# A change to a kernel

A Trainium2 kernel in raw Bass. Each change is traced through the code before it is run; then its result is given, and at the end why.

## The inputs

From the reference program:

~~~python
D_MODEL = 1024
BATCH = 1
SEQ = 512
DEPTH = 2
GRID_W = 64
CTX_LEN = 256
N_MIXERS = 2
N_LAYERS_A = (DEPTH + N_MIXERS - 1) // N_MIXERS
N_LAYERS_B = DEPTH // N_MIXERS
N_MOD = 6
NORM_EPS = 1e-6
CHUNK = 128
GMLP_WIDTH = 2 * D_MODEL
GMLP_GROUP_CH = 128
GMLP_GROUPS = GMLP_WIDTH // GMLP_GROUP_CH
LN_EPS = 1e-5
RWKV_HEAD = 64
RWKV_HEADS = D_MODEL // RWKV_HEAD
DECAY_LORA = 64
AAA_LORA = 64
GATE_LORA = 160
GN_EPS = 64e-5
N_DIR = 2
N_GROUPS = 4
EXPERTS_PER_GROUP = 8
N_EXPERTS = N_GROUPS * EXPERTS_PER_GROUP
EXPERT_HIDDEN = 512
TOP_K = 2
MOE_BLOCK = 128
HEAD_DIM = 64
BLOCK = 128
A_HEADS = 8
A_KV_HEADS = 2
A_WINDOW = 128
B_HEADS = 8
B_CONFIGS = ((128, 1), (512, 4), (2048, 16))
NUM_BUCKETS = 32
MAX_DISTANCE = 2048
C_HEADS = 16
C_Q_RANK = 256
C_KV_RANK = 128
C_NOPE = 64
C_ROPE = 32
C_V = 64
ROPE_THETA = 10000.0
EPS = 1e-6
A_WIDTH = A_HEADS * HEAD_DIM
A_KV_WIDTH = A_KV_HEADS * HEAD_DIM
B_WIDTH = B_HEADS * HEAD_DIM
AB_WIDTH = A_WIDTH + B_WIDTH
def setup_inputs(seed=0):
    out = dict(first_inputs(seed))
    for name, value in second_inputs(seed + 1).items():
        if name != "x":
            out[name + "_2"] = value
    return out
def setup_inputs(seed=0):
    import zlib
    import numpy as np
    out = dict(_drawn_inputs(seed))
    spreads = {}
    factors = {'ga_b_in': 4.689,
     'ga_ln_g': 3.171,
     'ga_ln_b': 8.0,
     'ga_b_out': 4.057,
     'rw_w1': 6.46,
     'rw_w2': 7.443,
     'rw_a1': 2.755,
     'rw_k_k': 2.849,
     'rw_ln_g': 2.81,
     'rw_ln_b': 8.0,
     'moe_b_grp': 4.407,
     'moe_b_exp': 7.235,
     'norm_w_2': 8.0,
     'ab_sinks_2': 8.0,
     'c_q_norm_2': 8.0,
     'c_kv_norm_2': 8.0,
     'final_norm_2': 2.817}
    for name, (base, spread) in spreads.items():
        noise = np.random.default_rng([zlib.crc32(name.encode()), seed]).standard_normal(out[name].shape)
        drawn = base * np.exp(spread * noise) if base else spread * noise
        out[name] = jnp.asarray(drawn.astype(out[name].dtype))
    for name, factor in factors.items():
        out[name] = (out[name] * factor).astype(out[name].dtype)
    return out
~~~

## The kernel

This version passes the check below. Parts that the changes do not touch are left out, as marked.

~~~python
from contextlib import ExitStack, contextmanager
import numpy as np
import concourse.bass as bass
from concourse import mybir
P = 128
F32 = mybir.dt.float32
I32 = mybir.dt.int32
U32 = mybir.dt.uint32
ALU = mybir.AluOpType
ACT = mybir.ActivationFunctionType
AX = mybir.AxisListType.X
D = 1024
KD = D // P
T = 512
TC = 256
NT = T // P
NTA = (T + TC) // P
# ... lines 18 to 22 left out
HALF = 512
ROWS = 32
CAP = 3 * ROWS
@contextmanager
def signals(nc, names, soft=None):
    soft = soft or {}
    with ExitStack() as held:
        sems = [soft[n] if n in soft else held.enter_context(nc.semaphore(n)) for n in names.split()]
        hard = [s for n, s in zip(names.split(), sems) if n not in soft]
        yield sems
        with nc.Block() as block:
            @block.sync
            def _(sp):
                for s in hard:
                    sp.sem_clear(s)
            if len(hard) < len(sems):
                @block.gpsimd
                def _(pool):
                    pool.dma_reset()
                    for n in names.split():
                        if n in soft:
                            pool.sem_clear(soft[n])
# ... lines 45 to 55 left out
    return bass.AP(tensor=ap.tensor, offset=ap.offset + offset, ap=[[0, parts], [1, n]])
# ... lines 57 to 65 left out
    return side_by_side({"ident": i == j, "before": i < j, "ones": np.ones((P, P)), "iota": np.tile(np.arange(P), (P, 1)),
                         "caps": np.tile(CAP + ROWS * np.arange(21), (P, 1)), "tokens": i[:, :NTA] + P * j[:, :NTA]})
def scan_constants():
    i, j = np.meshgrid(np.arange(P), np.arange(P), indexing="ij")
    at, to = np.meshgrid(np.arange(P) % CHUNK, np.arange(CHUNK), indexing="ij")
# ... lines 71 to 76 left out
    while size <= CHUNK:
        quarter = (at // size == to // size) & (at % size >= size // 2) & (to % size < size // 2)
        turned = (at // size == to // size) & (to % size >= size // 2) & (at % size < size // 2)
# ... lines 80 to 84 left out
CHUNK = 64
# ... lines 86 to 90 left out
class Core:
    def __init__(self, nc, held, ins):
        self.nc, self.ins = nc, ins
        sb = lambda name, shape, dt=F32: held.enter_context(nc.sbuf_tensor(name, shape, dt))
        self.x = sb("x_tokens", [P, NTA, D])
        self.const = sb("const_cols", [P, CONST.shape[1]])
        self.ps = held.enter_context(nc.psum_tensor("banks", [P, 8, HALF], F32))
        self.calls = 0
        self.soft = {n: held.enter_context(nc.semaphore(n)) for n in
                     "cols_in params_in pos_in x_in x_in0 x_in1 y_out y_out0 y_out1 back_in0 back_in1".split()}
        self.y_rows = nc.dram_tensor("y_rows", [E * CAP + blocks_beyond(NTA) * ROWS, D], F32, kind="Internal").ap()
        self.mods = nc.dram_tensor("mods", [2, 2, NMOD, D], F32, kind="Internal").ap()
    def c(self, name, parts=P):
        at, n = WHERE[name]
        return self.const[0:parts, at:at + n]
# ... lines 106 to 110 left out
    return bass.AP(tensor=ins["ada_b"].tensor, offset=ins["ada_b"].offset + (layer * NMOD + m0) * D + j * QW, ap=[[0, 2], [D, m1 - m0], [1, QW]])
def load_start(core, c_cols):
    nc, ins = core.nc, core.ins
    FIRST = 2
    with ExitStack() as held:
        sb = lambda name, shape, dt=F32: held.enter_context(nc.sbuf_tensor(name, shape, dt))
# ... lines 117 to 120 left out
        sems = held.enter_context(signals(nc, "c_in const_in x_loaded silu_done c_turned c_ready cleared bias_in w_in0 w_in1 product added scaled stored dve_chain"))
# ... lines 122 to 177 left out
def norm_turn(core, tiles, gains, shifts, eps, hT, keep=None, loads=None, router=None):
# ... lines 179 to 182 left out
    tag = core.calls
    srcs = list({name(row): row for row in gains + shifts if row is not None}.values())
    place = {name(row): k for k, row in enumerate(srcs)}
# ... lines 186 to 193 stand in the diff
        spread_in, squared, rooted, rstd_ready, scaled, h_ready, turned, moved_low, moved_high, chain_s, act_s = sems
        if keep is not None:
            keep, kept = keep
        with nc.Block() as block:
            @block.sync
            def _(sp):
                for k, (ap, at) in enumerate(srcs):
# ... lines 201 to 206 stand in the diff
                for j, t in enumerate(tiles):
                    chain(act.activation(junk[:, :], core.x[:, t, :], ACT.Square, accum_out=ss[:, j:j + 1]))
                act.sem_inc(squared, 1)
                act.wait_ge(rooted, 1)
                act.activation(rs[:, :], ss[:, :], ACT.Sqrt).then_inc(rstd_ready, 1)
# ... lines 212 to 218 stand in the diff
            @block.vector
            def _(dve):
                chain = Chain(dve, chain_s)
# ... lines 222 to 224 left out
                chain(dve.reciprocal(rs[:, :], rs[:, :]))
                dve.wait_ge(spread_in, 16 * len(srcs))
                def evacuate(j):
                    dve.wait_ge(turned, 2 * j + 1)
# ... lines 229 to 243 stand in the diff
                evacuate(n - 1)
            @block.tensor
            def _(pe):
                def logits(j):
                    wr, router_in = router
                    if j == 0:
                        pe.wait_ge(router_in, 64)
# ... lines 251 to 253 left out
                    for k in range(KD):
                        pe.matmul(core.ps[:, LOGITS, t * ROUTER:(t + 1) * ROUTER], hT[:, k, t * P:(t + 1) * P], wr[:, k, :], start=k == 0, stop=k == KD - 1)
                for j in range(n):
                    pe.wait_ge(h_ready, j + 1)
                    if j >= 2:
                        pe.wait_ge(moved_low, j - 1)
                        pe.wait_ge(moved_high, j - 1)
# ... lines 261 to 267 stand in the diff
                if router is not None:
                    logits(n - 1)
def mod_row(core, layer, stream, m):
    return (core.mods, ((layer * 2 + stream) * NMOD + m) * D)
def gmlp(core, hT, c_cols):
# ... lines 273 to 279 left out
    with ExitStack() as held:
        sb = lambda name, shape, dt=F32: held.enter_context(nc.sbuf_tensor(name, shape, dt))
# ... lines 282 to 295 left out
        REST = [(0, m) for m in range(2, NMOD)] + [(1, m) for m in range(NMOD)]
        WS_BANKS = (6, 7, 0, 1)
        SLOTS, UNIT, BEGIN = 4, 2, 2
# ... lines 299 to 306 left out
        sems = held.enter_context(signals(nc, "consts_in ln_g_in ln_b_in cols_in w0_in w1_in v_sum v_biased v_done u_sum u_done ws_turned ws_ready dve_chain varied rooted zeros_set y_cleared mod_cleared mod_bias_in ada_in0 ada_in1 ada_in2 ada_in3 ada_used mod_added mod_scaled mod_stored", core.soft))
# ... lines 308 to 314 left out
        with nc.Block() as block:
            @block.sync
            def _(sp):
# ... lines 318 to 323 left out
                def load_ada(u):
                    layer, m = REST[u // (KD // UNIT)]
# ... lines 326 to 342 left out
                for layer, m0, n0, n1 in ((0, 2, 0, NMOD - 2), (1, 0, NMOD - 2, len(REST))):
                    for j in range(STRIPS):
                        sp.dma_start(core.mods[layer][:, m0:NMOD, j * QW:(j + 1) * QW], mod[strip_rows(j), n0:n1, :]).then_inc(mod_stored, 16)
# ... lines 346 to 351 left out
            def _(pool):
# ... lines 353 to 356 left out
                beyond = core.y_rows[E * CAP:, :].rearrange("r (q c) -> (r q) c", c=HALF // 2).rearrange("(n p) c -> p n c", p=P)
                pool.dma_start(beyond, zeros[:, :].unsqueeze(1).to_broadcast([P, beyond.shape[1], HALF // 2])).then_inc(y_cleared, 16)
                pool.wait_ge(y_cleared, 16)
            @block.tensor
            def _(pe):
# ... lines 362 to 385 left out
                for g in range(KW):
                    pe.transpose(core.ps[:, WS_BANKS[g // 4], (g % 4) * P:(g % 4 + 1) * P], ws[:, g, :], core.c("ident")).then_inc(ws_turned, 1)
# ... lines 388 to 478 left out
        sems = held.enter_context(signals(nc, "mixed multiplied wo_in0 wo_in1 out_sum added rows_in dve_chain2"))
# ... lines 480 to 536 left out
                        last.then_inc(out_sum, 1)
E = 32
EG = 8
NG = 4
# ... lines 541 to 546 stand in the diff
    tl = nt * P
    nb = E + blocks_beyond(nt) + 1
    with ExitStack() as held:
# ... lines 550 to 556 stand in the diff
        home = sb("row_of_choice", [P, 2, nt], U32)
        beyond = sb("blocks_beyond", [P, blocks_beyond(nt) + 2], I32)
        xb = sb("x_rows_beyond", [ROWS, D])
        gate_src = ins["moe_w_gate"][layer].rearrange("e (k p) f -> e p k f", p=P)
        up_src = ins["moe_w_up"][layer].rearrange("e (k p) f -> e p k f", p=P)
# ... lines 562 to 570 stand in the diff
                sp.dma_start(wr[:, :, NG:], ins["moe_w_exp"][layer].rearrange("(k p) n -> p k n", p=P)).then_inc(router_in, 16)
# ... lines 572 to 588 stand in the diff
    with ExitStack() as held:
        sb = lambda name, shape, dt=F32: held.enter_context(nc.sbuf_tensor(f"{name}_{layer}", shape, dt))
        logits = sb("router_logits", [P, nt, ROUTER])
# ... lines 592 to 609 left out
        s = held.enter_context(signals(nc, "dve_chain shifted exp_done second exp2_done chosen placed spread tabled"))
        chain_s, shifted, exp_done, second, exp2_done, chosen, placed, spread, tabled = s
        iota, caps, tokens = core.c("iota"), core.c("caps"), core.c("tokens")
        per = lambda ap, n: ap.unsqueeze(2).to_broadcast([P, nt, n])
        over = lambda ap, n: ap.unsqueeze(1).to_broadcast([P, nt, n])
        flat = lambda ap: ap.rearrange("p a t -> p (a t)")
# ... lines 616 to 623 stand in the diff
                sums = core.ps[:, 1, 0:(nt + 1) * E].rearrange("p (t e) -> p t e", e=E)
                pe.matmul(core.ps[:, 1, 0:(nt + 1) * E], core.c("before"), both[:, :, :].rearrange("p t e -> p (t e)"), start=True, stop=False)
                for u in range(nt):
                    last = pe.matmul(sums[:, u + 1:, :], core.c("ones"), both[:, u, :].unsqueeze(1).to_broadcast([P, nt - u, E]), start=False, stop=u == nt - 1)
                last.then_inc(placed, 1)
                pe.wait_ge(spread, 1)
                for n in range(2 * nt):
                    last = pe.matmul(core.ps[0:CAP, 2, 0:nb], lane_hot[:, n, :], token_at[:, n, :], start=n == 0, stop=n == 2 * nt - 1)
# ... lines 632 to 639 left out
            def _(dve):
# ... lines 641 to 679 left out
                where, moved, blk, first, got, row = (slot[:, n, :] for n in range(6))
# ... lines 681 to 698 left out
                last.then_inc(spread, 1)
                dve.tensor_tensor(owner[:, :, :], whole.unsqueeze(1).to_broadcast([P, nbb + 1, E]), iota[:, 0:nbb + 1].unsqueeze(2).to_broadcast([P, nbb + 1, E]), ALU.is_le)
                dve.scalar_tensor_tensor(back[:, :], got, float(-E), first, ALU.add, ALU.mult)
                dve.tensor_copy(beyond[:, 0:1], whole[:, E - 1:E])
                do(dve.scalar_tensor_tensor(row, got, float(CAP), row, ALU.mult, ALU.add))
                dve.tensor_reduce(owners[:, :], owner[:, :, :], AX, ALU.add)
                do(dve.scalar_tensor_tensor(row, back[:, :], float(ROWS - CAP), row, ALU.mult, ALU.add))
                dve.tensor_copy(flat(home[:, :, :]), row)
# ... lines 707 to 713 stand in the diff
    GROUPS, QUARTERS = CAP // ROWS, P // ROWS
    FQ, DQ = F // QUARTERS, D // QUARTERS
    y_blocks = y_rows[0:E * CAP, :].rearrange("(b g l) (q c) -> b q l g c", g=GROUPS, l=ROWS, q=QUARTERS)
    with ExitStack() as held:
        sb = lambda name, shape, dt=F32: held.enter_context(nc.sbuf_tensor(f"{name}_{layer}", shape, dt))
# ... lines 719 to 722 left out
        hT = sb("hidden_turned", [P, GROUPS, P])
        ys = sb("y_out_rows", [P, 2, GROUPS, DQ])
        s = held.enter_context(signals(nc, "x_in0 x_in1 x_turned x_low x_high gu_sum silu_done h_ready h_turned hT_ready y_sum y_low y_high y_out0 y_out1 x_in", core.soft))
        x_in0, x_in1, x_turned, x_low, x_high, gu_sum, silu_done, h_ready, h_turned, hT_ready, y_sum, y_low, y_high, y_out0, y_out1, x_beyond = s
        x_in, y_out = [x_in0, x_in1], [y_out0, y_out1]
        strip = lambda j: slice(ROWS * j, ROWS * (j + 1))
        with nc.Block() as block:
            @block.sync
# ... lines 731 to 745 stand in the diff
            def _(pool):
                def gather(e):
                    pool.indirect_dma_start(xs[:, e % 2, :], None, h_rows, bass.IndirectOffsetOnAxis(ap=index[0:CAP, e:e + 1].bitcast(U32), axis=0)).then_inc(x_in[e % 2], 16)
                gather(0)
                gather(1)
                for e in range(E):
# ... lines 752 to 759 left out
                    if e + 2 == E:
                        pool.indirect_dma_start(xb[:, :], None, h_rows, bass.IndirectOffsetOnAxis(ap=index[0:ROWS, E:E + 1].bitcast(U32), axis=0)).then_inc(x_beyond, 16)
# ... lines 762 to 765 left out
            def _(pe):
                def turn_x(e):
# ... lines 768 to 771 left out
                    for k in range(KD):
                        last = pe.transpose(ps[:, X_LOW + k // 4, (k % 4) * CAP:(k % 4 + 1) * CAP], xs[:, e % 2, k * P:(k + 1) * P], core.c("ident", CAP)[:, 0:CAP])
                    last.then_inc(x_turned, 1)
                def gate_up(e, g):
                    if e:
                        pe.wait_ge(h_ready, GROUPS * (e - 1) + g + 1)
# ... lines 778 to 784 stand in the diff
                    if e or g:
                        pe.wait_ge(hT_ready, GROUPS * e + g)
                    pe.transpose(ps[:, H, g * P:(g + 1) * P], h[:, g, :], core.c("ident")).then_inc(h_turned, 1)
                def down(e, g):
                    pe.wait_ge(hT_ready, GROUPS * e + g + 1)
# ... lines 790 to 793 left out
                    for k in range(KF):
                        for j in range(QUARTERS):
                            last = pe.matmul(ps[strip(j), Y + g // 2, (g % 2) * DQ:(g % 2 + 1) * DQ], hT[:, g, strip(k)], wd[:, e % 2, k, j * DQ:(j + 1) * DQ],
                                             start=k == 0, stop=k == KF - 1)
                    if g:
                        last.then_inc(y_sum, 1)
                turn_x(0)
                for e in range(E):
# ... lines 802 to 809 stand in the diff
                    gate_up(e, 2)
                    turn_h(e, 1)
                    if e + 1 < E:
                        turn_x(e + 1)
                    turn_h(e, 2)
                    pe.wait_ge(down_in[r], 16 * (e // 2 + 1))
                    for g in range(GROUPS):
                        down(e, g)
            @block.scalar
            def _(act):
                def move_x(e):
                    act.wait_ge(x_turned, e + 1)
                    if e >= 2:
                        act.wait_ge(gu_sum, GROUPS * (e - 1))
                    act.activation(xT[:, e % 2, 4:8, :].rearrange("p k c -> p (k c)"), ps[:, X_HIGH, 0:4 * CAP], ACT.Copy).then_inc(x_high, 1)
                move_x(0)
                for e in range(E):
                    for g in range(GROUPS):
                        act.wait_ge(gu_sum, GROUPS * e + g + 1)
                        if e:
                            act.wait_ge(h_ready, GROUPS * (e - 1) + g + 1)
                        act.activation(sg[:, g, :], ps[:, GU + g, 0:FQ], ACT.Silu).then_inc(silu_done, 1)
# ... lines 832 to 838 left out
            def _(dve):
                def move_x(e):
                    dve.wait_ge(x_turned, e + 1)
                    if e >= 2:
                        dve.wait_ge(gu_sum, GROUPS * (e - 1))
                    dve.tensor_copy(xT[:, e % 2, 0:4, :].rearrange("p k c -> p (k c)"), ps[:, X_LOW, 0:4 * CAP]).then_inc(x_low, 1)
                def hidden(e, g):
                    dve.wait_ge(silu_done, GROUPS * e + g + 1)
                    if e:
                        dve.wait_ge(h_turned, GROUPS * (e - 1) + g + 1)
                    dve.tensor_tensor(h[:, g, :], sg[:, g, :], ps[:, GU + g, FQ:2 * FQ], ALU.mult).then_inc(h_ready, 1)
                def move_h(e, g):
                    dve.wait_ge(h_turned, GROUPS * e + g + 1)
# ... lines 852 to 868 left out
def experts_beyond(core, layer, nt, h_rows, y_rows, index, beyond, xb, next_gu, next_d, wgu, wd, gate_src, up_src, down_src):
    nc, ps = core.nc, core.ps
    X, GU, H, Y = 0, 1, 2, 3
    QUARTERS = P // ROWS
    FQ, DQ = F // QUARTERS, D // QUARTERS
    strip = lambda j: slice(ROWS * j, ROWS * (j + 1))
    y_blocks = y_rows[E * CAP:, :].rearrange("(b l) (q c) -> q l b c", l=ROWS, q=QUARTERS)
    with ExitStack() as held:
        sb = lambda name, shape, dt=F32: held.enter_context(nc.sbuf_tensor(f"{name}_b{layer}", shape, dt))
# ... lines 878 to 881 left out
        hT = sb("hidden_turned", [P, P])
        ys = sb("y_out_rows", [P, DQ])
        left = nc.values_load(beyond[0:1, 0:1], min_val=0, max_val=blocks_beyond(nt))
        def block_beyond(b):
            with signals(nc, "lanes_set x_in gu_here d_here x_turned x_moved gu_sum silu_done h_ready h_turned hT_ready y_sum y_ready y_stored", core.soft) as (
                    lanes_set, x_in, gu_here, d_here, x_turned, x_moved, gu_sum, silu_done, h_ready, h_turned, hT_ready, y_sum, y_ready, y_stored):
                with nc.Block() as block:
                    @block.sync
                    def _(sp):
                        e = sp.value_load(beyond[0:1, bass.ds(b + 2, 1)], min_val=0, max_val=E - 1)
                        sp.wait_ge(next_gu, 32)
                        sp.sem_clear(next_gu)
                        sp.sem_inc(gu_here, 1)
                        sp.wait_ge(next_d, 16)
# ... lines 896 to 903 stand in the diff
                    def _(pool):
                        pool.tensor_copy(lanes[:, :], index[0:ROWS, bass.ds(b + E + 1, 1)]).then_inc(lanes_set, 1)
                        pool.wait_ge(lanes_set, 1)
                        pool.wait_ge(x_turned, 1)
                        pool.indirect_dma_start(xb[:, :], None, h_rows, bass.IndirectOffsetOnAxis(ap=lanes[:, 0:1].bitcast(U32), axis=0)).then_inc(x_in, 16)
                        pool.wait_ge(x_in, 16)
                    @block.tensor
                    def _(pe):
                        for k in range(KD):
                            last = pe.transpose(ps[:, X, k * ROWS:(k + 1) * ROWS], xb[:, k * P:(k + 1) * P], core.c("ident", ROWS)[:, 0:ROWS])
                        last.then_inc(x_turned, 1)
                        pe.wait_ge(x_moved, 1)
                        pe.wait_ge(gu_here, 1)
# ... lines 917 to 923 stand in the diff
                        pe.wait_ge(hT_ready, 1)
                        pe.wait_ge(d_here, 1)
                        for k in range(KF):
                            for j in range(QUARTERS):
                                last = pe.matmul(ps[strip(j), Y, 0:DQ], hT[:, strip(k)], wd[:, 0, k, j * DQ:(j + 1) * DQ], start=k == 0, stop=k == KF - 1)
                        last.then_inc(y_sum, 1)
                    @block.scalar
                    def _(act):
                        act.wait_ge(gu_sum, 1)
                        act.activation(sg[:, :], ps[:, GU, 0:FQ], ACT.Silu).then_inc(silu_done, 1)
                        act.wait_ge(y_ready, 1)
                        for j in range(QUARTERS):
                            act.dma_start(y_blocks[j][:, bass.ds(b, 1), :], ys[strip(j), :].unsqueeze(1)).then_inc(y_stored, 16)
                        act.wait_ge(y_stored, 16 * QUARTERS)
                    @block.vector
                    def _(dve):
# ... lines 940 to 942 left out
                        dve.tensor_tensor(h[:, :], sg[:, :], ps[:, GU, FQ:2 * FQ], ALU.mult).then_inc(h_ready, 1)
# ... lines 944 to 950 left out
def combine(core, layer, nt, y_rows, weights, home, next_gu, next_d):
    nc = core.nc
    with ExitStack() as held:
        sb = lambda name, shape, dt=F32: held.enter_context(nc.sbuf_tensor(f"{name}_{layer}", shape, dt))
# ... lines 955 to 959 left out
        with nc.Block() as block:
            @block.sync
            def _(sp):
# ... lines 963 to 965 left out
                sp.wait_ge(next_gu, 32)
                sp.wait_ge(next_d, 16)
            @block.gpsimd
            def _(pool):
                for t in range(nt):
                    if t >= 2:
                        pool.wait_ge(y_added, t - 1)
                    for c in range(2):
                        pool.indirect_dma_start(y[:, t % 2, c, :], None, y_rows, bass.IndirectOffsetOnAxis(ap=home[:, c, t:t + 1], axis=0)).then_inc(y_in[t % 2], 16)
# ... lines 975 to 990 left out
CHUNKS = TA // CHUNK
# ... lines 992 to 1014 left out
        sb = lambda name, shape, dt=F32: held.enter_context(nc.sbuf_tensor(name, shape, dt))
# ... lines 1016 to 1033 left out
    ps = core.ps
    HT2 = TA // 2
    with ExitStack() as held:
        sb = lambda name, shape, dt=F32: held.enter_context(nc.sbuf_tensor(name, shape, dt))
# ... lines 1038 to 1050 left out
        for kind, first in (("r", 2), ("k", 4)):
# ... lines 1052 to 1162 left out
        sb = lambda name, shape, dt=F32: held.enter_context(nc.sbuf_tensor(name, shape, dt))
# ... lines 1164 to 1168 left out
            "E": sb(f"exp_whole{q}", [P, DIRS, CHUNKS]),
        } for q in range(2)]
        outs = [{
            "F": sb(f"state_factor{q}", [P, DIRS, CHUNKS, CHUNK]), "G": sb(f"state_addend{q}", [P, DIRS, CHUNKS, CHUNK]),
# ... lines 1173 to 1197 left out
class Prepare:
# ... lines 1199 to 1201 left out
        self.core, self.c_, self.params, self.tw, self.ta, self.bonus = core, c_, params, tw, ta, bonus
        self.r_dram, self.k_dram, self.v_dram = r_dram, k_dram, v_dram
        sb = lambda name, shape: held.enter_context(core.nc.sbuf_tensor(name, shape, F32))
# ... lines 1205 to 1215 left out
        self.c, self.to = c, to
    def use(self, sems):
        self.s = dict(zip(self.SIGNALS.split(), sems))
    def alone(self):
        with signals(self.core.nc, self.SIGNALS) as sems:
# ... lines 1221 to 1237 left out
    def load(self, sp):
        s, ins, c = self.s, self.core.ins, self.c
        sp.dma_start(self.k, self.k_dram[bass.ds(c, 1)].rearrange("a p t -> p (a t)")).then_inc(s["k_in"], 16)
        sp.dma_start(self.w2[:, :], ins["rw_w2"][0].rearrange("z r d -> (z r) d")[:, bass.ds(c * P, P)]).then_inc(s["lora_in"], 16)
        sp.dma_start(self.a2[:, :], ins["rw_a2"][0].rearrange("z r d -> (z r) d")[:, bass.ds(c * P, P)]).then_inc(s["lora_in"], 16)
        sp.dma_start(self.r, self.r_dram[bass.ds(c, 1)].rearrange("a p t -> p (a t)")).then_inc(s["r_in"], 16)
        sp.dma_start(self.to["V"][:, :, :], self.v_dram.rearrange("(t p) d -> p t d", p=P)[:, :, bass.ds(c * P, P)]).then_inc(s["v_in"], 16)
        sp.wait_ge(s["v_in"], 16)
    def on_tensor(self, pe):
        s, ps, H2 = self.s, self.core.ps, TA // 2
# ... lines 1248 to 1273 left out
        s, ps, H2, pc = self.s, self.core.ps, TA // 2, self.pc
# ... lines 1275 to 1277 left out
        act.activation(self.kk, self.k, ACT.Copy, scale=col("k_k"))
# ... lines 1279 to 1310 left out
    def on_vector(self, dve):
        s, ps, H2, b, pc = self.s, self.core.ps, TA // 2, self.to, self.pc
        r, kk, kk2, km = self.r, self.kk, self.kk2, [self.km0, self.km1]
        by_chunk = lambda ap: ap.rearrange("p (c t) -> p c t", t=CHUNK)
        spread = lambda ap: ap.unsqueeze(2).to_broadcast([P, CHUNKS, CHUNK])
# ... lines 1316 to 1339 left out
        for half in range(2):
# ... lines 1341 to 1393 left out
class Scan:
# ... lines 1395 to 1400 left out
        self.core, self.c, self.b, self.S, self.y_tokens, self.y_dram = core, c, b, S, y_tokens, y_dram
    def use(self, sems):
        self.s = dict(zip(self.SIGNALS.split(), sems))
    def alone(self):
        with signals(self.core.nc, self.SIGNALS) as sems:
# ... lines 1406 to 1419 left out
    def store(self, sp):
        sp.wait_ge(self.s["y_moved"], 1)
        sp.dma_start(self.y_dram.rearrange("(t p) d -> p t d", p=P)[:, :, bass.ds(self.c * P, P)], self.y_tokens[:, :, :]).then_inc(self.s["y_stored"], 16)
        sp.wait_ge(self.s["y_stored"], 16)
    def on_tensor(self, pe):
        s, ps, b, S, NC, row = self.s, self.core.ps, self.b, self.S, self.NC, self.ROW
# ... lines 1426 to 1451 left out
        s, ps, b, S, NC = self.s, self.core.ps, self.b, self.S, self.NC
# ... lines 1453 to 1458 left out
                    dve.scalar_tensor_tensor(S[:, z, (j + 1) % 2, :], ps[:, 3, z * CHUNK:(z + 1) * CHUNK], b["E"][:, z, ch:ch + 1], b["G"][:, z, ch, :],
                                             ALU.mult, ALU.add).then_inc(s["state"], 1)
# ... lines 1461 to 1481 left out
def chunks(core, c_, b, scratch, scan, prepare):
    nc, ps = core.nc, core.ps
    PAIRS = [(4, 5), (0, 1), (2, 3)]
    out = b["kept"]
    with ExitStack() as held:
# ... lines 1487 to 1491 left out
        DVE = Turns(["LR_0", "LR_1", "XA_0", "XA_1", "MR_0", "MR_1"] + [f"XX{n}_{h}" for n in lv for h in range(2)] + ["QG", "F"])
# ... lines 1493 to 1511 left out
        with nc.Block() as block:
# ... lines 1513 to 1648 left out
                dve.tensor_copy(out["E"][:, :, :], b["E"][:, :, :])
# ... lines 1650 to 1689 left out
                        last = dve.tensor_tensor(out["F"][:, :, at, :], by_dir(fours(ps[:, 4 * cc + 2, 0:4 * CHUNK])),
                                                 c_("ident64").unsqueeze(1).unsqueeze(1).to_broadcast([P, DIRS, 2, CHUNK]), ALU.add)
# ... lines 1692 to 1737 left out
            def _(pool):
# ... lines 1739 to 1741 left out
                ident = c_("ident64").unsqueeze(1).to_broadcast([P, 8, CHUNK])
# ... lines 1743 to 1763 left out
def rwkv_out(core, layer, tg, tg2, bonus, v_dram, y_dram, x_parked):
    nc, ins, ps = core.nc, core.ins, core.ps
    HEADS = 2 * KD
    with ExitStack() as held:
        sb = lambda name, shape, dt=F32: held.enter_context(nc.sbuf_tensor(name, shape, dt))
# ... lines 1769 to 1771 left out
        spread = sb("head_gain_bias", [P, 3, D])
# ... lines 1773 to 1777 left out
        wo_in, small_in, y_in0, y_in1, gate_sum, centred, squares, var_ready, root_ready, y_ready, y_turned, yt_low, yt_high, out_sum, x_added, chain_s, x_in_again = s
# ... lines 1779 to 1781 left out
        with nc.Block() as block:
# ... lines 1783 to 1798 left out
            def _(pe):
# ... lines 1800 to 1807 left out
                for t in range(NT):
                    pe.wait_ge(y_ready, t + 1)
                    for half in range(2):
                        for k in range(4):
                            c0 = (half * 4 + k) * P
# ... lines 1813 to 1880 left out
C_Q, C_KV, ROPE = 256, 128, 32
QK = HD + ROPE
C_FIRST = C_Q + C_KV + ROPE
# ... lines 1884 to 1904 left out
def norm_in_place(core, gain, dst=None):
    nc = core.nc
    with ExitStack() as held:
        tag = "last" if dst is not None else "mid"
        sb = lambda name, shape, dt=F32: held.enter_context(nc.sbuf_tensor(f"{name}_{tag}", shape, dt))
        g = sb("gain_spread", [P, D])
        junk = sb("squares", [P, D])
# ... lines 1912 to 1943 left out
    nc, ps = core.nc, core.ps
    n = len(units)
    with ExitStack() as held:
        sb = lambda name, shape, dt=F32: held.enter_context(nc.sbuf_tensor(f"{name}_{tag}", shape, dt))
# ... lines 1948 to 2020 left out
def gated_out(core, tag, o, z, w, w_in):
    nc, ps = core.nc, core.ps
    with ExitStack() as held:
        sb = lambda name, shape, dt=F32: held.enter_context(nc.sbuf_tensor(f"{name}_{tag}", shape, dt))
        oT = sb("o_turned", [P, 2, KD, P])
        s = held.enter_context(signals(nc, "gated turned low high out_sum added"))
        gated, turned, low, high, out_sum, added = s
        with nc.Block() as block:
            @block.tensor
            def _(pe):
                def turn(t):
                    pe.wait_ge(gated, t + 1)
                    for half in range(2):
                        for k in range(4):
                            c0 = (half * 4 + k) * P
# ... lines 2036 to 2079 left out
def window_layer(core):
    nc, ins, ps = core.nc, core.ins, core.ps
    with ExitStack() as held:
        sb = lambda name, shape, dt=F32: held.enter_context(nc.sbuf_tensor(name, shape, dt))
# ... lines 2084 to 2094 left out
        for h in range(A_HEADS + B_HEADS):
            for t in range(NT):
                row = slice(64 * (h % 2), 64 * (h % 2) + 64)
                a = h < A_HEADS
                first = max(t - 1, 0) if a else 0
# ... lines 2100 to 2111 left out
    nc, ins, ps = core.nc, core.ins, core.ps
    with ExitStack() as held:
        sb = lambda name, shape, dt=F32: held.enter_context(nc.sbuf_tensor(name, shape, dt))
# ... lines 2115 to 2208 left out
    nc, ins, ps = core.nc, core.ins, core.ps
    with ExitStack() as held:
        sb = lambda name, shape, dt=F32: held.enter_context(nc.sbuf_tensor(name, shape, dt))
# ... lines 2212 to 2228 left out
def latent_inputs(core, hT, qT, kT, v, z, con):
    nc, ins, ps = core.nc, core.ins, core.ps
    HF = ROPE // 2
    with ExitStack() as held:
        sb = lambda name, shape, dt=F32: held.enter_context(nc.sbuf_tensor(name, shape, dt))
# ... lines 2234 to 2241 left out
        first = sb("c_first", [P, NT, C_FIRST])
        junk = sb("c_squares", [P, C_Q])
# ... lines 2244 to 2432 left out
        core = Core(nc, held, ins)
# ... lines 2434 to 2466 left out
~~~

## The check

Each version is built for the chip and then run in the instruction-level simulator with its race detector on. The run must end, and the outputs must be finite and agree with the reference within bounds. A version can fail by a data race, a semaphore race, a deadlock, NaN or inf, wrong values, a read of memory that it has not written, or a refusal by the build. The simulator fills memory that was never written with NaN and refuses most reads of bytes that still belong to an earlier tile. The race detector takes semaphore waits and drains, with what follows from them, as order. Queue order serves between TensorE's matmuls and transposes, except in the row-tile case below; on another engine it does not order a compute instruction's write after an earlier compute instruction's read, whatever the distance. It also counts as data races, when nothing orders them, two engines on one PSUM bank and 32-partition quadrant, reads included; two matmuls from different row tiles of one tiling mode into one bank and quadrant; and two Pool instructions in which different Q7 cores both read or both write the same 16 partitions, the cores being counted from each operand's start partition. A wait on an engine's compute instruction covers its earlier compute instructions. Most reads of SBUF or PSUM bytes last written under another tensor's name are refused, padding included.

## Change 1, to the kernel above

~~~diff
--- before.py
+++ after.py
@@ -186,8 +186,9 @@
     with ExitStack() as held:
         sb = lambda name, shape, dt=F32: held.enter_context(nc.sbuf_tensor(f"{name}_{tag}", shape, dt))
         spread = sb("spread_rows", [P, len(srcs), D])
-        h = sb("h_tokens", [P, 2, D])
-        junk = sb("squares", [P, D])
+        deep = 2 if keep is None else KEPT
+        h = sb("h_tokens", [P, deep, D])
+        junk = sb("squares", [P, D]) if keep is None else h[:, deep - 1, :]
         ss = sb("sum_squares", [P, n])
         rs = sb("rstd", [P, n])
         sems = held.enter_context(signals(nc, "spread_in squared rooted rstd_ready scaled h_ready turned moved_low moved_high dve_chain act_chain"))
@@ -201,6 +202,9 @@
                     sp.dma_start(spread[:, k, :], rows(ap, at, D)).then_inc(spread_in, 16)
                 if loads is not None:
                     loads(sp)
+                if keep is not None:
+                    for r in range(min(n, deep)):
+                        sp.wait_ge(kept[r], 16 * len(range(r, n, deep)))
             @block.scalar
             def _(act):
                 chain = Chain(act, act_s)
@@ -212,7 +216,7 @@
                 for j, t in enumerate(tiles):
                     if keep is not None:
                         act.wait_ge(h_ready, j + 1)
-                        act.dma_start(keep[t * P:(t + 1) * P, :], h[:, j % 2, :]).then_inc(kept[j % 2], 16)
+                        act.dma_start(keep[t * P:(t + 1) * P, :], h[:, j % deep, :]).then_inc(kept[j % deep], 16)
                     act.wait_ge(turned, 2 * j + 2)
                     act.activation(hT[:, 4:8, t * P:(t + 1) * P], core.ps[:, 2 * (j % 2) + 1, :].rearrange("p (k c) -> p k c", k=4),
                                    ACT.Copy).then_inc(moved_high, 1)
@@ -229,15 +233,15 @@
                     dve.tensor_copy(hT[:, 0:4, tiles[j] * P:(tiles[j] + 1) * P],
                                     core.ps[:, 2 * (j % 2), :].rearrange("p (k c) -> p k c", k=4)).then_inc(moved_low, 1)
                 for j, t in enumerate(tiles):
-                    if j >= 2:
-                        dve.wait_ge(turned, 2 * (j - 1))
+                    if j >= deep:
+                        dve.wait_ge(turned, 2 * (j - deep + 1))
                         if keep is not None:
-                            dve.wait_ge(kept[j % 2], 16 * (j // 2))
+                            dve.wait_ge(kept[j % deep], 16 * (j // deep))
                     g, s = place[name(gains[j])], shifts[j]
-                    op = dve.scalar_tensor_tensor(h[:, j % 2, :], core.x[:, t, :], rs[:, j:j + 1], spread[:, g, :], ALU.mult, ALU.mult)
+                    op = dve.scalar_tensor_tensor(h[:, j % deep, :], core.x[:, t, :], rs[:, j:j + 1], spread[:, g, :], ALU.mult, ALU.mult)
                     if s is not None:
                         chain(op)
-                        op = dve.tensor_tensor(h[:, j % 2, :], h[:, j % 2, :], spread[:, place[name(s)], :], ALU.add)
+                        op = dve.tensor_tensor(h[:, j % deep, :], h[:, j % deep, :], spread[:, place[name(s)], :], ALU.add)
                     op.then_inc(h_ready, 1)
                     if j >= 1:
                         evacuate(j - 1)
@@ -261,7 +265,7 @@
                     for half in range(2):
                         for k in range(4):
                             c0 = (half * 4 + k) * P
-                            last = pe.transpose(core.ps[:, 2 * (j % 2) + half, k * P:(k + 1) * P], h[:, j % 2, c0:c0 + P], core.c("ident"))
+                            last = pe.transpose(core.ps[:, 2 * (j % 2) + half, k * P:(k + 1) * P], h[:, j % deep, c0:c0 + P], core.c("ident"))
                         last.then_inc(turned, 1)
                     if router is not None and j:
                         logits(j - 1)
@@ -541,6 +545,8 @@
 F = 512
 KF = F // P
 ROUTER = NG + E
+KEPT = 5
+SPARE = E % 3
 LOGITS = 4
 def moe(core, layer, nt):
     nc, ins = core.nc, core.ins
@@ -550,7 +556,7 @@
         sb = lambda name, shape, dt=F32: held.enter_context(nc.sbuf_tensor(f"{name}_{layer}", shape, dt))
         h_rows = nc.dram_tensor(f"h_rows_{layer}", [tl, D], F32, kind="Internal").ap()
         y_rows = core.y_rows
-        wgu = sb("w_gate_up_ring", [P, 2, 2, KD, F])
+        wgu = [sb(f"w_gate_up{r}", [P, 2, KD, F]) for r in range(2)]
         wd = sb("w_down_ring", [P, 2, KF, D])
         weights = sb("choice_weights", [P, 2, nt])
         index = sb("cell_index", [CAP, nb], I32)
@@ -562,9 +568,9 @@
         down_src = ins["moe_w_down"][layer].rearrange("e (k p) d -> e p k d", p=P)
         wr = sb("router_w", [P, KD, ROUTER])
         br = sb("router_b", [P, ROUTER])
-        gate_in, gate_in1, up_in, up_in1, down_in, down_in1, router_in, kept0, kept1, next_gu, next_d = held.enter_context(
-            signals(nc, "gate_in0 gate_in1 up_in0 up_in1 down_in0 down_in1 router_in kept0 kept1 next_gu next_d"))
-        gate_in, up_in, down_in = [gate_in, gate_in1], [up_in, up_in1], [down_in, down_in1]
+        gu_in0, gu_in1, gu_in2, down_in, down_in1, router_in, kept0, kept1, kept2, kept3, kept4, next_gu, next_d = held.enter_context(
+            signals(nc, "gu_in0 gu_in1 gu_in2 down_in0 down_in1 router_in kept0 kept1 kept2 kept3 kept4 next_gu next_d"))
+        gu_in, down_in, kept = [gu_in0, gu_in1, gu_in2], [down_in, down_in1], [kept0, kept1, kept2, kept3, kept4]
         def loads(sp):
             with nc.allow_non_contiguous_dma(reason="router weights: rows of 4 and 32 columns"):
                 sp.dma_start(wr[:, :, 0:NG], ins["moe_w_grp"][layer].rearrange("(k p) n -> p k n", p=P)).then_inc(router_in, 16)
@@ -572,17 +578,21 @@
                 sp.dma_start(br[:, 0:NG], rows(ins["moe_b_grp"], layer * NG, NG)).then_inc(router_in, 16)
                 sp.dma_start(br[:, NG:], rows(ins["moe_b_exp"], layer * E, E)).then_inc(router_in, 16)
             for r in range(2):
-                sp.dma_start(wgu[:, r, 0, :, :], gate_src[r]).then_inc(gate_in[r], 16)
-                sp.dma_start(wgu[:, r, 1, :, :], up_src[r]).then_inc(up_in[r], 16)
+                sp.dma_start(wgu[r][:, 0, :, :], gate_src[r]).then_inc(gu_in[r], 16)
+                sp.dma_start(wgu[r][:, 1, :, :], up_src[r]).then_inc(gu_in[r], 16)
                 sp.dma_start(wd[:, r, :, :], down_src[r]).then_inc(down_in[r], 16)
+        def load_third(sp):
+            sp.dma_start(wgu[2][:, 0, :, :], gate_src[2]).then_inc(gu_in[2], 16)
+            sp.dma_start(wgu[2][:, 1, :, :], up_src[2]).then_inc(gu_in[2], 16)
         with nc.sbuf_tensor(f"h_turned_{layer}", [P, KD, tl], F32) as hT:
             norm_turn(core, list(range(nt)), [mod_row(core, layer, t >= NT, 4) for t in range(nt)],
-                      [mod_row(core, layer, t >= NT, 3) for t in range(nt)], 1e-6, hT, keep=(h_rows, [kept0, kept1]), loads=loads, router=(wr, router_in))
-        route(core, layer, nt, nb, br, [kept0, kept1], weights, index, home, beyond)
-        experts(core, layer, h_rows, y_rows, index, wgu, wd, gate_src, up_src, down_src, gate_in, up_in, down_in, beyond, xb, next_gu, next_d)
+                      [mod_row(core, layer, t >= NT, 3) for t in range(nt)], 1e-6, hT, keep=(h_rows, kept), loads=loads, router=(wr, router_in))
+        wgu.append(sb("w_gate_up2", [P, 2, KD, F]))
+        route(core, layer, nt, nb, br, weights, index, home, beyond, load_third)
+        experts(core, layer, h_rows, y_rows, index, wgu, wd, gate_src, up_src, down_src, gu_in, down_in, beyond, xb, next_gu, next_d)
         experts_beyond(core, layer, nt, h_rows, y_rows, index, beyond, xb, next_gu, next_d, wgu, wd, gate_src, up_src, down_src)
         combine(core, layer, nt, y_rows, weights, home, next_gu, next_d)
-def route(core, layer, nt, nb, br, kept, weights, index, home, beyond):
+def route(core, layer, nt, nb, br, weights, index, home, beyond, load_third):
     nc = core.nc
     nbb = blocks_beyond(nt)
     more = nbb // 2
@@ -616,8 +626,7 @@
         with nc.Block() as block:
             @block.sync
             def _(sp):
-                sp.wait_ge(kept[0], 16 * ((nt + 1) // 2))
-                sp.wait_ge(kept[1], 16 * (nt // 2))
+                load_third(sp)
             @block.tensor
             def _(pe):
                 pe.wait_ge(chosen, 1)
@@ -707,7 +716,7 @@
                 dve.tensor_scalar(beyond[:, 1:nbb + 2], owners[:, :], float(E - 1), None, ALU.min)
                 dve.wait_ge(tabled, 1)
                 dve.tensor_copy(index[:, :], core.ps[0:CAP, 2, 0:nb])
-def experts(core, layer, h_rows, y_rows, index, wgu, wd, gate_src, up_src, down_src, gate_in, up_in, down_in, beyond, xb, next_gu, next_d):
+def experts(core, layer, h_rows, y_rows, index, wgu, wd, gate_src, up_src, down_src, gu_in, down_in, beyond, xb, next_gu, next_d):
     nc = core.nc
     ps = core.ps
     X_LOW, X_HIGH, GU, H, Y = 0, 1, 2, 5, 6
@@ -731,15 +740,16 @@
             def _(sp):
                 for e in range(2, E):
                     r = e % 2
-                    sp.wait_ge(gu_sum, GROUPS * (e - 1))
-                    sp.dma_start(wgu[:, r, 0, :, :], gate_src[e]).then_inc(gate_in[r], 16)
-                    sp.dma_start(wgu[:, r, 1, :, :], up_src[e]).then_inc(up_in[r], 16)
+                    if e > 2:
+                        sp.wait_ge(gu_sum, GROUPS * (e - 2))
+                        sp.dma_start(wgu[e % 3][:, 0, :, :], gate_src[e]).then_inc(gu_in[e % 3], 16)
+                        sp.dma_start(wgu[e % 3][:, 1, :, :], up_src[e]).then_inc(gu_in[e % 3], 16)
                     sp.wait_ge(y_sum, 2 * (e - 1))
                     sp.dma_start(wd[:, r, :, :], down_src[e]).then_inc(down_in[r], 16)
                 first = sp.value_load(beyond[0:1, 1:2], min_val=0, max_val=E - 1)
-                sp.wait_ge(gu_sum, GROUPS * (E - 1))
-                sp.dma_start(wgu[:, 0, 0, :, :], gate_src[bass.ds(first, 1)].rearrange("a p k f -> p (a k) f")).then_inc(next_gu, 16)
-                sp.dma_start(wgu[:, 0, 1, :, :], up_src[bass.ds(first, 1)].rearrange("a p k f -> p (a k) f")).then_inc(next_gu, 16)
+                sp.wait_ge(gu_sum, GROUPS * (E - 2))
+                sp.dma_start(wgu[SPARE][:, 0, :, :], gate_src[bass.ds(first, 1)].rearrange("a p k f -> p (a k) f")).then_inc(next_gu, 16)
+                sp.dma_start(wgu[SPARE][:, 1, :, :], up_src[bass.ds(first, 1)].rearrange("a p k f -> p (a k) f")).then_inc(next_gu, 16)
                 sp.wait_ge(y_sum, 2 * (E - 1))
                 sp.dma_start(wd[:, 0, :, :], down_src[bass.ds(first, 1)].rearrange("a p k f -> p (a k) f")).then_inc(next_d, 16)
             @block.gpsimd
@@ -778,7 +788,7 @@
                     for k in range(KD):
                         for j in range(QUARTERS):
                             last = pe.matmul(ps[strip(j), GU + g, 0:2 * FQ].rearrange("p (a c) -> p a c", a=2), xT[:, e % 2, k, strip(g)],
-                                             wgu[:, e % 2, :, k, j * FQ:(j + 1) * FQ], start=k == 0, stop=k == KD - 1)
+                                             wgu[e % 3][:, :, k, j * FQ:(j + 1) * FQ], start=k == 0, stop=k == KD - 1)
                     last.then_inc(gu_sum, 1)
                 def turn_h(e, g):
                     pe.wait_ge(h_ready, GROUPS * e + g + 1)
@@ -802,8 +812,7 @@
                     r = e % 2
                     pe.wait_ge(x_low, e + 1)
                     pe.wait_ge(x_high, e + 1)
-                    pe.wait_ge(gate_in[r], 16 * (e // 2 + 1))
-                    pe.wait_ge(up_in[r], 16 * (e // 2 + 1))
+                    pe.wait_ge(gu_in[e % 3], 32 * (e // 3 + 1))
                     gate_up(e, 0)
                     gate_up(e, 1)
                     turn_h(e, 0)
@@ -896,8 +905,8 @@
                         sp.sem_clear(next_d)
                         sp.sem_inc(d_here, 1)
                         sp.wait_ge(gu_sum, 1)
-                        sp.dma_start(wgu[:, 0, 0, :, :], gate_src[bass.ds(e, 1)].rearrange("a p k f -> p (a k) f")).then_inc(next_gu, 16)
-                        sp.dma_start(wgu[:, 0, 1, :, :], up_src[bass.ds(e, 1)].rearrange("a p k f -> p (a k) f")).then_inc(next_gu, 16)
+                        sp.dma_start(wgu[SPARE][:, 0, :, :], gate_src[bass.ds(e, 1)].rearrange("a p k f -> p (a k) f")).then_inc(next_gu, 16)
+                        sp.dma_start(wgu[SPARE][:, 1, :, :], up_src[bass.ds(e, 1)].rearrange("a p k f -> p (a k) f")).then_inc(next_gu, 16)
                         sp.wait_ge(y_sum, 1)
                         sp.dma_start(wd[:, 0, :, :], down_src[bass.ds(e, 1)].rearrange("a p k f -> p (a k) f")).then_inc(next_d, 16)
                     @block.gpsimd
@@ -917,7 +926,7 @@
                         for k in range(KD):
                             for j in range(QUARTERS):
                                 last = pe.matmul(ps[strip(j), GU, 0:2 * FQ].rearrange("p (a c) -> p a c", a=2), xT[:, k, :],
-                                                 wgu[:, 0, :, k, j * FQ:(j + 1) * FQ], start=k == 0, stop=k == KD - 1)
+                                                 wgu[SPARE][:, :, k, j * FQ:(j + 1) * FQ], start=k == 0, stop=k == KD - 1)
                         last.then_inc(gu_sum, 1)
                         pe.wait_ge(h_ready, 1)
                         pe.transpose(ps[:, H, 0:P], h[:, :], core.c("ident")).then_inc(h_turned, 1)
~~~

### Trace

**1. Hunks in order.**
- `norm_turn` allocation: `deep` is 2 or `KEPT`=5. `h` becomes `[P, deep, D]`, and with `keep`, `junk` is `h[:, 4, :]`.
- `norm_turn` sync: new waits on `kept[r]`.
- `norm_turn` scalar: the store uses `j % deep`.
- `norm_turn` vector: slot `j % deep`, with waits on `turned` and `kept` from `j >= deep`.
- `norm_turn` tensor: the transposes read `h[:, j % deep]`.
- Constants: `KEPT = 5`, `SPARE = E % 3` = 2.
- `moe`: `wgu` becomes a list of tensors. `gu_in` x3 replaces gate and up semaphores, and there are five `kept`. `load_third` is added, and `w_gate_up2` is allocated after `hT` closes.
- `route`: its `kept` waits go and `load_third(sp)` comes in.
- `experts`: ring of three, `gu_sum` waits one expert earlier, PE waits on `gu_in[e % 3]`.
- `experts_beyond`: slot `SPARE` replaces slot 0.

**2. `junk` inside `h`.** ACT writes slot 4 with every Square. Can that meet DVE's write at j=4? The first DVE write of `h` comes after `dve.reciprocal(rs)`. The wait in front of it is in lines left out, but `rs` comes from the Sqrt that carries `rstd_ready`, and ACT issues that after all Squares. A wait on it covers ACT's earlier instructions. The Squares pass through `chain(...)` as before, so their writes to one place are ordered as they were. `junk[:, :]` on a two-dimensional access pattern is a legal full slice, and the destination is SBUF. `keep is None` is tested before `keep, kept = keep`, so the choice is made on the argument.

**3. Slots for n=6.** j=0..4 take slots 0..4 with no reuse. At j=5, slot 0: `dve.wait_ge(turned, 2 * (5 - 5 + 1))` = 2, which is both halves of tile 0. `kept[0] >= 16*(5//5)` = 16, the store of tile 0. DVE itself read slot 0 in the shift add at j=0. Is its own later write ordered after that read? The add increments `h_ready`, PE waits on it, transposes, and increments `turned`, on which DVE waits, so the chain is complete. For n=4 nothing is reused.

**4. The waits dropped at j=2..4.** DVE no longer waits `turned >= 2*(j-1)` there. Did they guard PSUM or `hT`? `evacuate(j-1)` still waits `turned >= 2*(j-1)+1` before reading bank `2*((j-1)%2)`. PE still waits `moved_low` and `moved_high` at j-1 before refilling a bank. ACT still waits `turned, 2 * j + 2`. The dropped waits only guarded the two-slot `h`.

**5. SP's new waits.** n=6: `len(range(0,6,5))`=2 gives 32 on `kept[0]`; r=1..4 give 16 each. The stores are j=0 and 5 on slot 0, one on each of the others, so every count is reached exactly. n=4: r=0..3 at 16, and `kept[4]` is unused. The store of j=5 goes out after `h_ready` 6, after DVE's wait for 16, so the 16 cannot be met by the later store. SP depends on ACT, and ACT on DVE, neither of which waits on SP after its loads are issued, so there is no cycle.

**6. Removed waits in `route`.** They ordered `h_rows` before the gathers in `experts`, and the stores' reads of `h` before reuse. Both now complete on SP inside the `norm_turn` block, before its end, hence before `route` allocates anything and before any gather.

**7. `w_gate_up2`.** It lies where `hT` and `norm_turn`'s buffers stood. Are any accesses to those bytes pending when `load_third` writes? PE reads of `hT`, DVE and ACT writes, and the `kept` stores end with the previous block. The `spread` loads were waited for by DVE (`16 * len(srcs)`). Loads still flying target `wgu[0]`, `wgu[1]` and `wd`, which are separate tensors; the router loads were waited for at 64. Both halves `[:, 0]` and `[:, 1]` are written, over the full KD×F, before a read under that name. `hT` is closed before the append, so allocations nest.

**8. Space.** Norm phase per partition: x 24576, const about 2156, `wgu` 65536, `wd` 32768, `xb` 4096, `wr`+`br` 1296, `hT` 24576, `spread` 16384 (four rows), `h` 20480: about 191900 bytes. Usable is about 208 KiB, 212992. Experts phase: 24576+2156+98304+32768+4096+1296 = 163196, plus `xs` 8192, `xT` 6144, `sg`, `h` and `hT` 4608, `ys` 6144: about 188300. `route` keeps about 49 KB for its tables. The large ones visible are `lane_hot` 12×96×4 = 4608, `token_at` (a few KB) and `owner` (a few KB); the rest of the list is left out. Nothing printed comes near 49 KB.

**9. Ring of three, SP side.** e=2: no gate load (done by `load_third`); `y_sum >= 2`, then `wd` slot 0. e=3: `gu_sum >= 3`, so expert 0 finished with slot 0. e=16: `gu_sum >= 42`, experts 0..13 done, and slot 1 was 13's. e=31: `gu_sum >= 87`, experts 0..28 done, and slot 1 was 28's. Each wait names exactly the previous owner.

**10. PE side.** `gu_in[e % 3] >= 32 * (e // 3 + 1)`. e=0,1,2: 32. e=3: 64. e=29: 320, with slot 2's experts 2..29 being ten. e=31: 352, eleven loads. Gate and up share a semaphore: can a partial count mislead? The Trainium skill's DMA page warns that a later DMA's increments can fill an earlier count. Here 32 needs both transfers in full, and the next pair on that semaphore is issued only after `gu_sum` shows the expert consumed it. `load_third`'s increments land on `gu_in[2]`, which `route` does not clear, since it belongs to `moe`.

**11. Cycle check.** PE at e needs SP's loads of e, behind `y_sum >= 2*(e-2)` from the preceding trip and `gu_sum >= 3*(e-2)`. Both are met by PE's experts up to e-3. `down(e)` needs `y_sum >= 2*(e-1)`, experts through e-2. No deadlock.

**12. The spare load.** `gu_sum >= 3*(E-2)` = 90 covers experts 0..29. Slot 2's last owner is 29; 30 and 31 use slots 0 and 1. `wd` slot 0 keeps `y_sum >= 62`, expert 30. The destination `[P, KD, F]` matches the rearranged source `p (a k) f`.

**13. `experts_beyond`.** PE reads `wgu[SPARE]` after `gu_here`, raised after `next_gu` 32. SP reloads after `gu_sum` 1. One slot is used consistently by all. The operand `[P, 2, 128]` matches the output `p a c`. Semaphores in `moe` go from 11 to 13.

**14. Weighing.** No fault was found. The riskiest new access is `load_third` writing bytes of the freed norm buffers while stores from `h` might still read; `sp.wait_ge(kept[r], 16 * len(range(r, n, deep)))` closes it. What remains open is space in `route` and unseen lines. The forecast is that the version passes.

Verdict before the run: it passes the check (chance of passing: 88 in 100).

### Result

The version passed the check.

## Why change 1 passed

A near version failed with a data race:

~~~text
RaceCondition: Single-core race (core 0)
WRITE(choice_0) without proper synchronization with prior op READ(h_tokens_2) that updates kept1 to 16, but this WRITE only waited on kept1 >= 0. The prior op is SDMA packets on HWDGE queue of Activation (qActDynamicHW) engines 0,1,2,3,4,5,6,7,8,9,10,11,12,13,14,15 (#29 on engine 0).
Prior Instruction I-2324 : ACT DMACopy wait:S[h_ready]>=2 out=[dt.float32@h_rows_0_set+131072:[[1024, 128], [1, 1024]]] in=[dt.float32@h_tokens_2_set+1024:[[5120, 128], [1, 1024]]] queue=qActDynamicHW mode=Copy oob_is_err=True cce_op=AluOpType.bypass single_packet=False ant_dge_precooked=True  update:S[kept1]+=16
[cut]
~~~

From that version to this one:

~~~diff
--- before.py
+++ after.py
@@ -203,4 +203,7 @@
                 if loads is not None:
                     loads(sp)
+                if keep is not None:
+                    for r in range(min(n, deep)):
+                        sp.wait_ge(kept[r], 16 * len(range(r, n, deep)))
             @block.scalar
             def _(act):
@@ -586,9 +589,9 @@
                       [mod_row(core, layer, t >= NT, 3) for t in range(nt)], 1e-6, hT, keep=(h_rows, kept), loads=loads, router=(wr, router_in))
         wgu.append(sb("w_gate_up2", [P, 2, KD, F]))
-        route(core, layer, nt, nb, br, kept, weights, index, home, beyond, load_third)
+        route(core, layer, nt, nb, br, weights, index, home, beyond, load_third)
         experts(core, layer, h_rows, y_rows, index, wgu, wd, gate_src, up_src, down_src, gu_in, down_in, beyond, xb, next_gu, next_d)
         experts_beyond(core, layer, nt, h_rows, y_rows, index, beyond, xb, next_gu, next_d, wgu, wd, gate_src, up_src, down_src)
         combine(core, layer, nt, y_rows, weights, home, next_gu, next_d)
-def route(core, layer, nt, nb, br, kept, weights, index, home, beyond, load_third):
+def route(core, layer, nt, nb, br, weights, index, home, beyond, load_third):
     nc = core.nc
     nbb = blocks_beyond(nt)
@@ -625,6 +628,4 @@
             def _(sp):
                 load_third(sp)
-                for r in range(min(nt, KEPT)):
-                    sp.wait_ge(kept[r], 16 * len(range(r, nt, KEPT)))
             @block.tensor
             def _(pe):
~~~

The weak place is the end of `norm_turn`. ACT's stores to `h_rows` read `h_tokens` by DMA, and once the block closes `route` may place its tables on those bytes. In this version SP runs `sp.wait_ge(kept[r], 16 * len(range(r, n, deep)))` inside the `norm_turn` block, so all stores have landed before any engine enters `route`.

The near version had the same counts, but on SP inside `route`'s block, beside `load_third(sp)`. A wait there orders only what follows that block; other engines in it start at once. The message shows this: the write to `choice_0` "only waited on kept1 >= 0" against the store of tile 1 (`h_rows_0` at +131072, slot 1 of a 5120-element row). The writer is likely DVE; the message does not name it.

The passing kernel before the change also waited in `route`. Likely its layout protected it: `hT` (24576 bytes) and `spread` (16384 with four rows) lay before `h`, while `w_gate_up2` now takes 32768 of that and pushes the tables towards `h`. The allocator is not printed.

The rule that a DMA has finished with its bytes only at its full semaphore count comes from the Trainium skill's DMA page; the pair comes from the message.

On a chip. No chip run of this version is shown, and a pass in the simulator leaves that open.

The trace in hindsight. The forecast was right. Step 5 found the counts exact (32 on `kept[0]`, 16 on the others for six tiles), and step 6 decided it by placing the completion before the block's end.

Step 6 holds of the removed waits "They ordered ... the stores' reads of `h` before reuse" only for reuse after `route`'s block: on SP in `route`'s own block they order nothing for that block's other engines, as the near run shows.

Step 14 names `load_third` as the riskiest writer. The observed pair was a `route` table, `choice_0`; the same line closes both.

Step 2 rested on a left-out wait and step 8 on `route`'s left-out shapes. The pass settles both for the check.

To carry over. When a change moves or enlarges buffers across phases, check that each DMA still reading a freed buffer is waited for before the block that reuses its bytes begins; a wait on one engine inside that block does not hold back the others.
